# A change to a kernel

A Trainium2 kernel in Tile. Each change is traced through the code before it is run; then its result is given, and at the end why.

## The inputs

From the reference program:

~~~python
D_MODEL = 1024
BATCH = 1
SEQ = 512
DEPTH = 2
N_META = 16
CHUNK = 64
EPS = 1e-6
HG_HEADS = 4
HG_DIM = 128
HG_WIDTH = HG_HEADS * HG_DIM
RET_HEADS = 4
RET_DK = 32
RET_DV = 64
RET_QK_WIDTH = RET_HEADS * RET_DK
RET_V_WIDTH = RET_HEADS * RET_DV
ROPE_BASE = 10000.0
LRU_WIDTH = 256
LRU_BLOCKS = 4
LRU_BLOCK = LRU_WIDTH // LRU_BLOCKS
LRU_CONV = 4
LRU_C = 8.0
D_MIX = HG_WIDTH + RET_V_WIDTH + LRU_WIDTH
IN_SIZES = (HG_WIDTH, HG_WIDTH, HG_WIDTH, HG_WIDTH,
            RET_QK_WIDTH, RET_QK_WIDTH, RET_V_WIDTH, RET_V_WIDTH,
            LRU_WIDTH, LRU_WIDTH)
IN_COLS = sum(IN_SIZES)
IN_SPLITS = tuple(int(s) for s in np.cumsum(IN_SIZES)[:-1])
D_FF = 2816
FFN_CONV = 3
N_MIXERS = 2
N_ATTN_LAYERS = (DEPTH + 1) // 2
N_GMLP_LAYERS = DEPTH // 2
DIFF_HEADS = 8
DIFF_HEAD_DIM = D_MODEL // DIFF_HEADS // 2
DIFF_V_DIM = 2 * DIFF_HEAD_DIM
DIFF_QK_WIDTH = DIFF_HEADS * 2 * DIFF_HEAD_DIM
DIFF_V_WIDTH = DIFF_HEADS * DIFF_V_DIM
Q_BLOCK = 128
GMLP_GROUPS = 8
def setup_inputs(seed=0):
    out = dict(first_inputs(seed))
    for name, value in second_inputs(seed + 1).items():
        if name != "x":
            out[name + "_2"] = value
    return out
def setup_inputs(seed=0):
    import zlib
    import numpy as np
    out = dict(_drawn_inputs(seed))
    spreads = {}
    factors = {'lru_gate_a_b': 6.231, 'lru_gate_i_b': 4.59}
    for name, (base, spread) in spreads.items():
        noise = np.random.default_rng([zlib.crc32(name.encode()), seed]).standard_normal(out[name].shape)
        drawn = base * np.exp(spread * noise) if base else spread * noise
        out[name] = __import__('jax').numpy.asarray(drawn.astype(out[name].dtype))
    for name, factor in factors.items():
        out[name] = (out[name] * factor).astype(out[name].dtype)
    return out
~~~

## The kernel

This version passes the check below. Parts that the changes do not touch are left out, as marked.

~~~python
import math
from contextlib import ExitStack
import numpy as np
import concourse.bass as bass
import concourse.tile as tile
from concourse import mybir
F32 = mybir.dt.float32
F32R = mybir.dt.float32r
AF = mybir.ActivationFunctionType
ALU = mybir.AluOpType
AX = mybir.AxisListType
PSUM = bass.MemoryType.PSUM
P = 128
D = 1024
KD = D // P
T1 = 528
T2 = 512
NMETA = 16
FF = 2816
KF = FF // P
DEPTH = 2
EPS = 1e-6
LNEPS = 1e-5
FGROUPS = ((0, 6), (6, 14), (14, 22))
LEVELS = (32, 16, 8, 4, 2, 1)
TP = 576
LAM0 = 0.8 - 0.6 * math.exp(-0.3 * 0)
TABLES = {
# ... lines 29 to 32 left out
def _w1_order():
    order = []
    for h in range(4):
        order += [("f", h, 4 + h), ("q", h, h), ("v", h, 8 + h)]
    order += [("lx", 0, 22), ("lx", 1, 23), ("rq", 0, 16), ("rk", 0, 17), ("rv", 0, 18), ("rv", 1, 19)]
    order += [("hg", h, 12 + h) for h in range(4)]
    order += [("ly", 0, 24), ("ly", 1, 25), ("rg", 0, 20), ("rg", 1, 21)]
    return order
W1_ORDER = _w1_order()
_COLS = {}
# ... lines 43 to 57 left out
NCOLS = _layout_cols()
class WStream:
    RAW = 3
    SPLIT = 4
    HALF = 4 * P
    def __init__(self, nc, pool):
        self.nc, self.pool = nc, pool
        self.items, self.halves = [], []
        self.raw, self.sp = {}, {}
        self.n_dma = self.n_split = self.i = 0
    def add(self, key, ap):
        n = ap.shape[1]
        for a in range(0, n, self.HALF):
            self.halves.append((len(self.items), a, min(n, a + self.HALF)))
        self.items.append((key, ap, len(self.halves)))
    def _dma(self, upto):
        while self.n_dma < min(upto, len(self.items)):
            ap = self.items[self.n_dma][1]
            t = self.pool.tile([P, 2 * self.HALF], F32, tag="raw", name="wraw", bufs=self.RAW)
            self.nc.sync.dma_start(t[:, 0:ap.shape[1]], ap)
            self.raw[self.n_dma] = t
            self.n_dma += 1
    def prime(self):
        self._dma(self.RAW)
    def _split(self, upto):
        while self.n_split < min(upto, len(self.halves)):
            u, a, b = self.halves[self.n_split]
            self._dma(u + self.RAW)
            t, n = self.raw[u], b - a
            hi = self.pool.tile([P, self.HALF], F32R, tag="hi", name="whi", bufs=self.SPLIT)
            lo = self.pool.tile([P, self.HALF], F32R, tag="lo", name="wlo", bufs=self.SPLIT)
            self.nc.scalar.activation(out=hi[:, 0:n], in_=t[:, a:b], func=AF.Copy)
            self.nc.vector.tensor_tensor(lo[:, 0:n], t[:, a:b], hi[:, 0:n].bitcast(F32), ALU.subtract)
            self.sp[self.n_split] = (hi, lo, n // P)
            self.n_split += 1
    def get(self, key):
        u = self.halves[self.i][0]
        k, _, end = self.items[u]
        assert k == key, (k, key)
        while self.i < end:
            i = self.i
            self.i += 1
            self._split(i + self.SPLIT - 1)
            yield self.sp.pop(i)
class Model:
    def __init__(self, tc, io, stop=None):
        assert set(self.MERGE) == set(range(KD))
        self.tc, self.nc, self.io, self.stop = tc, tc.nc, io, stop
        self.pending_norm = None
        self.budget = 0.0
        self.table, self.table_load, self.table_users = None, None, []
    def col(self, name, j=0):
        c, n = _COLS[name]
        assert j < n
        return self.cols[:, c + j:c + j + 1]
    def tt(self, out, a, b, op):
        self.nc.vector.tensor_tensor(out, a, b, op)
    def ts(self, out, a, s1, op0, s2=None, op1=None):
        if op1 is None:
            self.nc.vector.tensor_scalar(out=out, in0=a, scalar1=s1, scalar2=None, op0=op0)
        else:
            self.nc.vector.tensor_scalar(out=out, in0=a, scalar1=s1, scalar2=s2, op0=op0, op1=op1)
    def stt(self, out, a, s, b, op0, op1):
        self.nc.vector.scalar_tensor_tensor(out=out, in0=a, scalar=s, in1=b, op0=op0, op1=op1)
    def after(self, later, earlier):
        self.tc.add_manual_dep(
            later.ins, earlier.ins.name,
            mybir.DependencyInfo(mybir.DependencyClass.NoSync, mybir.DependencyReason.DATA), reason="activation tables")
    def act(self, out, a, f, **k):
        want = TABLES.get(f)
        if want is not None and want != self.table:
            load = self.nc.scalar.preload_act_table_set(want)
            for i in self.table_users:
                self.after(load, i)
            self.table, self.table_load, self.table_users = want, load, []
        i = self.nc.scalar.activation(out=out, in_=a, func=f, **k)
        if want is not None:
            self.after(i, self.table_load)
            self.table_users.append(i)
    def mm(self, out, lhsT, rhs, start=True, stop=True, **k):
        self.nc.tensor.matmul(out, lhsT, rhs, start=start, stop=stop, **k)
    def split_scaled(self, src, gcol, hi, lo):
        self.act(hi, src, AF.Copy, scale=gcol)
        self.stt(lo, src, gcol, hi.bitcast(F32), ALU.mult, ALU.subtract)
    def split(self, src, hi, lo):
        self.act(hi, src, AF.Copy)
        self.tt(lo, src, hi.bitcast(F32), ALU.subtract)
    def unit(self, key, x):
        ps = self.new_g()
        parts = self.parts(ps)
        k, last = 0, self.ws.items[self.ws.halves[self.ws.i][0]][1].shape[1] // P - 1
        for hi, lo, n in self.ws.get(key):
            for j in range(n):
                wh, wl = hi[:, j * P:(j + 1) * P], lo[:, j * P:(j + 1) * P]
                xh, xl = x(k)
                for ww, xx, a, b in ((wh, xh, k == 0, False), (wh, xl, False, False), (wl, xh, False, k == last)):
                    for o, c in parts:
                        self.mm(o, ww, xx[:, c], start=a, stop=b)
                k += 1
            if self.budget and k <= last:
                self.advance(self.budget)
        if self.pending_norm is not None:
            f, self.pending_norm = self.pending_norm, None
            f()
        return ps
    def new_g(self):
        if self.T == T1:
            return self.psum.tile([P, 2, 512], F32, tag="g", name="g", bufs=2)
        return self.psum.tile([P, 512], F32, tag="g", name="g", bufs=4)
    def new_s(self):
        return self.psum.tile([P, 512], F32, tag="s", name="s", bufs=4)
    def hv(self, k):
        return self.h[k][:, T1 - self.T:T1]
    def parts(self, ps):
        if self.T == T1:
            return [(ps[:, 0, 0:264], slice(0, 264)), (ps[:, 1, 0:264], slice(264, 528))]
        return [(ps[:, :], slice(0, 512))]
    def pv(self, ps):
        if self.T == T1:
            return ps[:, :, 0:264]
        return ps[:, :]
    def tv(self, t, n0=0):
        v = t[:, n0:n0 + self.T]
        if self.T == T1:
            return v.rearrange("p (a b) -> p a b", a=2)
        return v
    def xg(self, k):
        return self.xhi[k], self.xlo[k]
    def prep(self, k, gname):
        T = self.T
        self.split_scaled(self.hv(k), self.col(gname, k), self.xhi[k][:, 0:T], self.xlo[k][:, 0:T])
        sq = self.np.tile([P, T1], F32, tag="sq", name="sq", bufs=1)
        if k == 0:
            self.act(self.ssq[:, 0:T], self.hv(k), AF.Square)
        else:
            self.act(sq[:, 0:T], self.hv(k), AF.Square)
            self.tt(self.ssq[:, 0:T], self.ssq[:, 0:T], sq[:, 0:T], ALU.add)
    def finish_norm(self):
        T = self.T
        if T == T1:
            pss = [self.new_s(), self.new_s()]
            parts = [(pss[0][:, 0:264], slice(0, 264)), (pss[1][:, 0:264], slice(264, 528))]
        else:
            pss = [self.new_s()]
            parts = [(pss[0][:, 0:512], slice(0, 512))]
        for o, c in parts:
            self.mm(o, self.ones_d, self.ssq[:, c])
        self.rsqrt_parts(self.rstd, parts, self.eps, EPS)
    def rsqrt_parts(self, out, parts, epscol, eps):
        n = max(c.stop for _, c in parts)
        w = self.np.tile([P, T1], F32, tag="nw", name="nw", bufs=1)
        x = self.np.tile([P, T1], F32, tag="nx", name="nx", bufs=1)
        for o, c in parts:
            self.act(out[:, c], o, AF.Ln, bias=epscol)
            self.ts(x[:, c], o, eps, ALU.add, -0.5, ALU.mult)
        self.act(out[:, 0:n], out[:, 0:n], AF.Exp, scale=-0.5)
        self.tt(w[:, 0:n], out[:, 0:n], out[:, 0:n], ALU.mult)
        self.tt(w[:, 0:n], w[:, 0:n], x[:, 0:n], ALU.mult)
        self.stt(out[:, 0:n], w[:, 0:n], 1.5, out[:, 0:n], ALU.add, ALU.mult)
    def units(self):
        io = self.io
        ws = self.ws
# ... lines 220 to 225 left out
        for l in range(DEPTH):
            self.ffn_units((1, l, 1), io["w2a_up"][l], io["w2a_down"][l])
            if l == 0:
                for h in range(8):
                    for n, kind in enumerate("qkv"):
                        ws.add((1, l, kind, h), io["wa_in"][n * 8 + h])
# ... lines 232 to 243 left out
    def ffn_seq(self):
        seq = []
        for gi, (a, b) in enumerate(FGROUPS):
            for n, f in enumerate(range(a, b)):
                seq.append(("up", f))
                if gi and n == 1:
                    seq.append(("down", gi - 1))
        seq.append(("down", len(FGROUPS) - 1))
        return seq
    def ffn_units(self, key, up, down):
        ws = self.ws
        for what, n in self.ffn_seq():
            if what == "up":
                ws.add(key + ("gate", n), up[n])
                ws.add(key + ("val", n), up[KF + n])
            else:
                a, b = FGROUPS[n]
                for m in range(KD):
                    ws.add(key + ("down", n, m), down[m][:, a * P:b * P])
    def run(self):
        tc, nc, io = self.tc, self.nc, self.io
        with ExitStack() as ctx:
            cp = ctx.enter_context(tc.tile_pool(name="const", bufs=1))
            hp = ctx.enter_context(tc.tile_pool(name="h", bufs=1))
            wp = ctx.enter_context(tc.tile_pool(name="w", bufs=1))
            self.np = ctx.enter_context(tc.tile_pool(name="norm", bufs=1))
            self.h = [hp.tile([P, T1], F32, name=f"h{k}") for k in range(KD)]
            self.xhi = [hp.tile([P, T1], F32R, name=f"xhi{k}") for k in range(KD)]
            self.xlo = [hp.tile([P, T1], F32R, name=f"xlo{k}") for k in range(KD)]
            self.ssq = hp.tile([P, T1], F32, name="ssq")
            self.rstd = hp.tile([P, T1], F32, name="rstd")
            self.cols = cp.tile([P, NCOLS], F32, name="cols")
            self.eps = cp.tile([P, 1], F32, name="eps")
            self.lneps = cp.tile([P, 1], F32, name="lneps")
            self.ones_d = cp.tile([P, P], F32, name="ones_d")
            self.ones_h = cp.tile([P, P], F32, name="ones_h")
            self.ones_b = cp.tile([P, P], F32, name="ones_b")
            self.ident = cp.tile([P, P], F32, name="ident")
            self.perm = cp.tile([P, P], F32, name="perm")
            self.tri = cp.tile([P, P], F32, name="tri")
            self.neg = cp.tile([P, P], F32, name="neg")
# ... lines 285 to 299 left out
            with tc.tile_pool(name="ps1", bufs=1, space=PSUM, reuse_waits="tile") as self.psum:
# ... lines 301 to 304 left out
            with tc.tile_pool(name="ps2", bufs=1, space=PSUM, reuse_waits="tile") as self.psum:
                self.block2()
    def dump(self):
        for k in range(KD):
            self.nc.sync.dma_start(self.io["dbg"][k][:, 0:self.T], self.hv(k))
    def phase(self, n):
        if self.stop == n:
            self.dump()
            return True
        return False
# ... lines 315 to 317 left out
        self.pending_norm = self.finish_norm
# ... lines 319 to 333 left out
    def ffn1(self, l):
        tc, nc = self.tc, self.nc
        nextg = f"norm_mix_g{l + 1}" if l + 1 < DEPTH else None
        with tc.tile_pool(name="ffn1", bufs=1, reuse_waits="tile") as fp:
            u = {}
            for kind in ("gate", "val"):
                for b in range(2):
                    u[kind, b] = fp.tile([P, 2 + T1], F32, name=f"u{kind}{b}")
                    nc.gpsimd.memset(u[kind, b][:, 0:2], 0.0)
            ghi, glo = {}, {}
            def conv(kind, f, ps):
                t = u[kind, f % 2]
                j = f + (KF if kind == "val" else 0)
                self.tt(self.tv(t, 2), self.pv(ps), self.tv(self.rstd), ALU.mult)
                y = fp.tile([P, T1], F32, tag="y" + kind, name="y", bufs=2)
                cw = f"ffn_conv_w{l}"
                self.act(y, t[:, 2:2 + T1], AF.Identity, scale=self.col(cw, 2 * 44 + j), bias=self.col(f"ffn_conv_b{l}", j))
                self.stt(y, t[:, 1:1 + T1], self.col(cw, 44 + j), y, ALU.mult, ALU.add)
                self.stt(y, t[:, 0:T1], self.col(cw, j), y, ALU.mult, ALU.add)
                return y
            for what, n in self.ffn_seq():
                if what == "up":
# ... lines 356 to 359 left out
                    ghi[n] = fp.tile([P, T1], F32R, tag="ghi", name="ghi", bufs=10)
                    glo[n] = fp.tile([P, T1], F32R, tag="glo", name="glo", bufs=10)
# ... lines 362 to 374 left out
    def prep_final(self, k):
        sq = self.np.tile([P, T1], F32, tag="sq", name="sq", bufs=1)
        if k == 0:
            self.act(self.ssq, self.h[k], AF.Square)
        else:
            self.act(sq, self.h[k], AF.Square)
            self.tt(self.ssq, self.ssq, sq, ALU.add)
    def block2(self):
        ps = self.new_s()
# ... lines 384 to 388 left out
        self.pending_norm = self.finish_norm
# ... lines 390 to 401 left out
    def ffn2(self, l, which, nextg):
        tc, nc = self.tc, self.nc
        key = (1, l, which)
        with tc.tile_pool(name="ffn2", bufs=1, reuse_waits="tile") as fp:
            ghi, glo = {}, {}
            for what, n in self.ffn_seq():
                if what == "up":
                    ps = self.unit(key + ("gate", n), self.xg)
                    yg = fp.tile([P, T2], F32, tag="yg", name="yg", bufs=3)
# ... lines 411 to 413 left out
                    yv = fp.tile([P, T2], F32, tag="yv", name="yv", bufs=3)
                    self.tt(yv, ps, self.rstd[:, 0:T2], ALU.mult)
                    self.tt(yv, yg, yv, ALU.mult)
                    ghi[n] = fp.tile([P, T2], F32R, tag="ghi", name="ghi", bufs=10)
                    glo[n] = fp.tile([P, T2], F32R, tag="glo", name="glo", bufs=10)
# ... lines 419 to 432 left out
    def start(self, gen, name):
        self.streams.append([gen, next(gen, None), name])
    def step(self, s):
        s[1] = next(s[0], None)
        if s[1] is None:
            self.streams.remove(s)
    def ready(self, s):
        return len(s[1]) < 3 or s[1][2]()
    def advance(self, budget):
        for s in list(self.streams):
            first = True
            while s[1] is not None and self.ready(s):
                kind, cost = s[1][:2]
                if (kind == "T" and not first) or (budget <= 0 and cost > 0):
                    break
                budget -= cost
                first = False
                self.step(s)
    def until(self, *flag):
        while flag not in self.flags:
            for s in list(self.streams):
                if self.ready(s):
                    self.step(s)
                    break
            else:
                raise AssertionError(flag)
    def finish_streams(self):
        while self.streams:
            self.advance(1000.0)
    def lb_setup(self):
        p = self.persist
        m, e0, e1, r = (p.tile([P, 4], F32, name=f"lbt{i}") for i in range(4))
        self.lbA, self.lbc1, self.lbc2 = (p.tile([P, 4], F32, name=f"lbc{i}") for i in range(3))
# ... lines 466 to 485 left out
        self.c8, self.nc8 = p.tile([P, 4], F32, name="c8"), p.tile([P, 4], F32, name="nc8")
        lam, e, s, s2, q = (p.tile([P, 4], F32, name=f"lrt{i}") for i in range(5))
# ... lines 488 to 491 left out
        self.act(e, e, AF.Exp, scale=-1.0)
# ... lines 493 to 505 left out
    MERGE = (0, 1, 2, 3, 6, 7, 4, 5)
    def mixer1(self, l):
        tc, nc, io = self.tc, self.nc, self.io
        self.streams = []
        self.flags = set()
        with ExitStack() as ctx:
            op = ctx.enter_context(tc.tile_pool(name="on", bufs=1, reuse_waits="tile"))
            self.on = [op.tile([P, T1], F32, name=f"on{k}") for k in range(KD)]
            mixp = tc.tile_pool(name="mix", bufs=1, reuse_waits="tile")
            self.mx = mx = mixp.__enter__()
            self.maskl = mx.tile([P, 7 * 64], F32, name="maskl")
            self.reset = mx.tile([P, TP], F32, name="reset")
            self.gw = mx.tile([P, 2, 2, P], F32, name="gw")
            nc.scalar.dma_start(self.reset, io["reset"])
            nc.scalar.dma_start(self.maskl, io["maskl"])
            self.sc = mx.tile([P, 4 * P], F32, name="sc")
            self.kz = mx.tile([P, 8 * P], F32, name="kz")
# ... lines 523 to 530 left out
            for kind, j, _ in W1_ORDER:
                ps = self.unit((0, l, kind, j), self.xg)
                if kind in "fqv":
# ... lines 534 to 537 left out
                    t = mx.tile([P, TP], F32, tag="h" + kind, name="h" + kind, bufs=2 if kind != "f" else 1)
# ... lines 539 to 544 left out
                elif kind == "lx":
                    t = mx.tile([P, 4 + T1], F32, tag="lx", name="lx", bufs=2)
# ... lines 547 to 551 left out
                elif kind in ("rq", "rk", "rv"):
                    t = mx.tile([P, T1], F32, tag=kind, name=kind, bufs=2 if kind == "rv" else 1)
# ... lines 554 to 557 left out
                else:
                    t = mx.tile([P, T1], F32, tag="gate", name="gate", bufs=2)
# ... lines 560 to 573 left out
            mp = ctx.enter_context(tc.tile_pool(name="merge", bufs=1, reuse_waits="tile"))
            mhi = [mp.tile([P, T1], F32R, name=f"mhi{k}") for k in range(KD)]
            mlo = [mp.tile([P, T1], F32R, name=f"mlo{k}") for k in range(KD)]
# ... lines 577 to 587 left out
    def two_parts(self):
        a, b = self.new_s(), self.new_s()
        return [(a[:, 0:264], slice(0, 264)), (b[:, 0:264], slice(264, 528))]
    def hgrn(self, l, hd, z, q, v):
        mx, nc = self.mx, self.nc
        def tmp(name, bufs):
            return mx.tile([P, TP], F32, tag=name, name=name, bufs=bufs)
# ... lines 595 to 598 left out
        self.act(t1, t1, AF.Exp, scale=-1.0)
        self.act(t1, t1, AF.Ln, bias=1.0)
# ... lines 601 to 616 left out
        eb, qe, kp, E = tmp("eb", 1), tmp("qe", 1), tmp("kp", 1), tmp("E", 2)
# ... lines 618 to 624 left out
        ps, ps2, ps3 = self.new_s(), self.new_s(), self.new_s()
# ... lines 626 to 631 left out
        vT = mx.tile([P, 640], F32, tag="vT", name="vT", bufs=1)
# ... lines 633 to 638 left out
        def level(m):
            E = tmp("E", 2)
            pt = mx.tile([P, TP], F32, tag=f"lev{m}", name="lev", bufs=1)
# ... lines 642 to 659 left out
        st = mx.tile([P, 8 * P], F32, tag="st", name="st", bufs=1)
# ... lines 661 to 668 left out
        sct = mx.tile([16, 16], F32, tag="sct", name="sct", bufs=1)
        for j in range(4):
# ... lines 671 to 677 left out
            mk = mx.tile([P, 7 * 64], F32, tag="mk", name="mk", bufs=1)
# ... lines 679 to 684 left out
        ps = self.new_s()
# ... lines 686 to 689 left out
        mk = mx.tile([P, 7 * 64], F32, tag="mk", name="mk", bufs=1)
# ... lines 691 to 705 left out
        sq, r = tmp("lev1", 1), tmp("lev2", 1)
# ... lines 707 to 712 left out
        for ps, c in parts:
# ... lines 714 to 717 left out
    def lru(self, l, x0, x1):
        mx, nc = self.mx, self.nc
        def tmp(m):
            return mx.tile([P, TP], F32, tag=f"lev{m}", name="lev", bufs=1)[:, 0:T1]
# ... lines 722 to 739 left out
        for c in range(2):
# ... lines 741 to 743 left out
            d = mx.tile([P, TP], F32, tag="E", name="E", bufs=2)[:, 0:T1]
# ... lines 745 to 758 left out
    def retention(self, l, rq, rk, v0, v1):
        mx, nc = self.mx, self.nc
        def tmp(name, bufs=1, n=T1):
            return mx.tile([P, n], F32, tag=name, name=name, bufs=bufs)
# ... lines 763 to 777 left out
        vt = []
# ... lines 779 to 788 left out
        for pair in range(2):
# ... lines 790 to 834 left out
            self.tt(o, o, r, ALU.mult)
            self.flags.add(("on", 4 + pair))
    def attention(self, l):
        tc, nc = self.tc, self.nc
        self.streams, self.flags = [], set()
        with tc.tile_pool(name="attn", bufs=1, reuse_waits="tile") as self.mx:
            mx = self.mx
            ohi = [mx.tile([P, T2], F32R, name=f"ohi{k}") for k in range(KD)]
            olo = [mx.tile([P, T2], F32R, name=f"olo{k}") for k in range(KD)]
            self.attn_setup()
            self.budget = 4.0
            raw = {}
            for h in range(8):
                for kind in "qkv":
                    ps = self.unit((1, l, kind, h), self.xg)
                    if kind == "q" and h >= 3:
                        self.until("a", h - 3)
                    t = mx.tile([P, T2], F32, tag="a" + kind, name="a" + kind, bufs=3)
                    self.tt(t, ps, self.rstd[:, 0:T2], ALU.mult)
                    raw[kind] = t
                    if kind == "v":
                        self.start(self.diff_head(raw["q"], raw["k"], raw["v"], ohi[h], olo[h], h), f"a{h}")
                    self.advance(4.0)
            self.finish_streams()
            self.budget = 0.0
            for m in range(KD):
                ps = self.unit((1, l, "aout", m), lambda k: (ohi[k], olo[k]))
                self.tt(self.hv(m), ps, self.hv(m), ALU.add)
                self.prep(m, f"ffn2_norm{l}")
            self.pending_norm = self.finish_norm
    def attn_setup(self):
        mx = self.mx
        self.lam = mx.tile([P, 1], F32, name="lam")
        self.gq = mx.tile([P, 1], F32, name="gq")
        self.gs = mx.tile([P, 1], F32, name="gs")
        pr = mx.tile([P, 2], F32, name="lampr")
        ones = mx.tile([P, P], F32, name="ones")
        self.nc.vector.memset(ones, 1.0)
        self.ts(self.gq, self.col("q_norm"), 64 ** -0.5, ALU.mult)
        self.ts(self.gs, self.col("subln"), 1.0 - LAM0, ALU.mult)
        self.tt(pr[:, 0:1], self.col("lamq1"), self.col("lamk1"), ALU.mult)
        self.tt(pr[:, 1:2], self.col("lamq2"), self.col("lamk2"), ALU.mult)
        ps = self.new_s()
        self.mm(ps[:, 0:2], ones, pr)
        self.act(pr, ps[:, 0:2], AF.Exp)
        self.tt(self.lam, pr[:, 1:2], pr[:, 0:1], ALU.subtract)
        self.ts(self.lam, self.lam, -LAM0, ALU.add)
    def diff_head(self, q, k, v, ohi, olo, h):
        mx, nc = self.mx, self.nc
        def tmp(name, bufs=2, n=T2):
            return mx.tile([P, n], F32, tag=name, name=name, bufs=bufs)
        yield "V", 0.1, lambda: h < 2 or ("qk", h - 1) in self.flags
        sq, sk = tmp("sq"), tmp("sk")
        self.act(sq, q, AF.Square)
        self.act(sk, k, AF.Square)
        yield "T", 5.2
        p1, p2, p3 = self.new_s(), self.new_s(), self.new_s()
        self.mm(p1, self.ones_b, sq)
        self.mm(p2, self.ones_b, sk)
        for j in range(4):
            nc.tensor.transpose(p3[:, j * P:(j + 1) * P], v[:, j * P:(j + 1) * P], self.ident)
        vT = tmp("vT", 3)
        self.act(vT, p3, AF.Copy)
        self.rsqrt_parts(sq, [(p1[:, :], slice(0, 512))], self.eps, EPS)
        self.stt(q, q, self.gq, sq, ALU.mult, ALU.mult)
        self.rsqrt_parts(sk, [(p2[:, :], slice(0, 512))], self.eps, EPS)
        self.stt(k, k, self.col("k_norm"), sk, ALU.mult, ALU.mult)
        self.flags.add(("qk", h))
        o = tmp("ao", 3)
        aTs = {}
        def scores(i):
            L = (i + 1) * P
            ps = (self.new_s(), self.new_s())
            for c in range(2):
                r = slice(64 * c, 64 * c + 64)
                self.mm(ps[c][:, 0:L], q[r, i * P:L], k[r, 0:L])
            return ps
        def softmax(i, ps):
            L = (i + 1) * P
            m, zz = tmp("am", 4, 2), tmp("az", 4, 2)
            p = (tmp("p0", 2), tmp("p1", 2))
            for c in range(2):
                self.tt(ps[c][:, i * P:L], ps[c][:, i * P:L], self.neg, ALU.add)
                nc.vector.tensor_reduce(out=m[:, c:c + 1], in_=ps[c][:, 0:L], op=ALU.max, axis=AX.X)
            self.ts(m, m, -1.0, ALU.mult)
            for c in range(2):
                self.act(p[c][:, 0:L], ps[c][:, 0:L], AF.Exp, bias=m[:, c:c + 1], accum_out=zz[:, c:c + 1])
            nc.vector.reciprocal(zz, zz)
            self.tt(zz[:, 1:2], zz[:, 1:2], self.lam, ALU.mult)
            self.ts(p[1][:, 0:L], p[1][:, 0:L], zz[:, 1:2], ALU.mult)
            self.stt(p[0][:, 0:L], p[0][:, 0:L], zz[:, 0:1], p[1][:, 0:L], ALU.mult, ALU.add)
            return p[0]
        def trans(i, a):
            ps = self.new_s()
            for j in range(i + 1):
                nc.tensor.transpose(ps[:, j * P:(j + 1) * P], a[:, j * P:(j + 1) * P], self.ident)
            aT = tmp("aT")
            self.act(aT[:, 0:(i + 1) * P], ps[:, 0:(i + 1) * P], AF.Copy)
            return aT
        def ov(i, aT):
            ps = self.new_s()
            for j in range(i + 1):
                self.mm(ps[:, 0:P], vT[:, j * P:(j + 1) * P], aT[:, j * P:(j + 1) * P], j == 0, j == i)
            self.act(o[:, i * P:(i + 1) * P], ps[:, 0:P], AF.Copy)
        a, aT = {}, {}
        for i in range(6):
            yield "T", 2.5 if i < 4 else 0.1
            if 2 <= i:
                ov(i - 2, aT[i - 2])
            if 1 <= i < 5:
                aT[i - 1] = trans(i - 1, a[i - 1])
            if i < 4:
                ps = scores(i)
            if i < 4:
                a[i] = softmax(i, ps)
        so = tmp("so")
        self.act(so, o, AF.Square)
        yield "T", 3.2
        p1 = self.new_s()
        self.mm(p1, self.ones_h, so)
        self.rsqrt_parts(so, [(p1[:, :], slice(0, 512))], self.eps, EPS)
        self.stt(o, o, self.gs, so, ALU.mult, ALU.mult)
        self.split(o, ohi, olo)
        self.flags.add(("a", h))
    def gmlp(self, l):
        tc, nc, io = self.tc, self.nc, self.io
        self.streams, self.flags = [], set()
        with tc.tile_pool(name="gmlp", bufs=1, reuse_waits="tile") as self.mx:
            mx = self.mx
            bv = mx.tile([P, 2 * D], F32, name="bv")
            wT = mx.tile([P, 8, P], F32, name="wT")
            wsum = mx.tile([P, 8, P], F32, name="wsum")
            bs = mx.tile([P, 8, P], F32, name="bs")
            ones = mx.tile([P, P], F32, name="gones")
# ... lines 969 to 972 left out
            vt = [mx.tile([P, 2 * D], F32, name=f"vt{n}") for n in range(4)]
            st = [mx.tile([P, 4, 6], F32, name=f"st{n}") for n in range(4)]
            self.rtok = mx.tile([P, 4], F32, name="rtok")
            self.tt(wT, wT, self.tri.rearrange("p (g t) -> p g t", g=1).to_broadcast([P, 8, P]), ALU.mult)
            for half in range(2):
                ps = self.new_s()
                self.mm(ps, ones, wT[:, 4 * half:4 * half + 4, :].rearrange("p g t -> p (g t)"))
                self.act(wsum[:, 4 * half:4 * half + 4, :].rearrange("p g t -> p (g t)"), ps, AF.Copy)
            for n in range(4):
                pss = [(self.new_g if n % 2 == 0 else self.new_s)() for _ in range(4)]
                for kp in range(4):
                    for kk, (wh, wl, _) in enumerate(self.ws.get((1, l, "gv", n, kp))):
                        k = 2 * kp + kk
                        for t in range(4):
                            c = slice(t * P, (t + 1) * P)
                            self.mm(pss[t], self.xhi[k][:, c], wh, k == 0, False)
                            self.mm(pss[t], self.xlo[k][:, c], wh, False, False)
                            self.mm(pss[t], self.xhi[k][:, c], wl, False, k == 7)
                    if n == 0 and kp == 1:
                        self.pending_norm()
                        self.pending_norm = None
                        self.token_rstd()
                c = slice(n * 512, (n + 1) * 512)
                for t in range(4):
                    self.stt(vt[t][:, c], pss[t], self.rtok[:, t:t + 1], bv[:, c], ALU.mult, ALU.add)
# ... lines 998 to 1000 left out
            def spatial():
                for t in range(4):
                    yield "V", 0.8
                    mv, r, nm = (mx.tile([P, n], F32, tag="ln" + str(i), name="ln", bufs=2) for i, n in enumerate((2, 1, 1)))
                    nc.vector.bn_aggr(out=mv, in_=st[t])
                    w, x = (mx.tile([P, 1], F32, tag="lw" + str(i), name="lw", bufs=2) for i in range(2))
                    self.act(r, mv[:, 1:2], AF.Ln, bias=self.lneps)
                    self.act(r, r, AF.Exp, scale=-0.5)
                    self.ts(x, mv[:, 1:2], LNEPS, ALU.add, -0.5, ALU.mult)
                    self.tt(w, r, r, ALU.mult)
                    self.tt(w, w, x, ALU.mult)
                    self.stt(r, w, 1.5, r, ALU.add, ALU.mult)
                    self.stt(nm, mv[:, 0:1], -1.0, r, ALU.mult, ALU.mult)
                    self.act(vt[t], vt[t], AF.Identity, scale=r, bias=nm)
                for j in range(16):
# ... lines 1016 to 1020 left out
                    tb = mx.tile([P, P], F32, tag="tb", name="tb", bufs=2)
                    s = mx.tile([P, T2], F32, tag="sg", name="sg", bufs=2)
# ... lines 1023 to 1026 left out
                    ghi[j] = mx.tile([P, T2], F32R, tag="ghi", name="ghi", bufs=9)
                    glo[j] = mx.tile([P, T2], F32R, tag="glo", name="glo", bufs=9)
                    self.split(s, ghi[j], glo[j])
            self.start(spatial(), "s")
            def out(half):
                while 8 * half + 7 not in ghi:
                    self.advance(100.0)
                for m in range(KD):
                    ps = self.unit((1, l, "gout", half, m), lambda k: (ghi[8 * half + k], glo[8 * half + k]))
                    if half == 0:
                        self.stt(self.hv(m), ps, self.col("gmlp_b_out", m), self.hv(m), ALU.add, ALU.add)
                    else:
                        self.tt(self.hv(m), ps, self.hv(m), ALU.add)
                        self.prep(m, f"ffn2_norm{l}")
            for half in range(2):
                for j in range(8 * half, 8 * half + 8):
                    ps = self.unit((1, l, "gu", j), self.xg)
                    u = mx.tile([P, T2], F32, tag="u", name="u", bufs=8)
# ... lines 1045 to 1050 left out
    def gcol(self, which, j):
        return self.col("ln_g" if which == "g" else "ln_b", j)
    def token_rstd(self):
        mx = self.mx
        ps = self.new_s()
        for t in range(4):
            self.mm(ps[:, t:t + 1], self.ssq[:, t * P:(t + 1) * P], self.ones_d[:, 0:1])
        w, x = (mx.tile([P, 4], F32, name=f"tr{i}") for i in range(2))
        r = self.rtok
        self.act(r, ps[:, 0:4], AF.Ln, bias=self.eps)
        self.act(r, r, AF.Exp, scale=-0.5)
        self.ts(x, ps[:, 0:4], EPS, ALU.add, -0.5, ALU.mult)
        self.tt(w, r, r, ALU.mult)
        self.tt(w, w, x, ALU.mult)
        self.stt(r, w, 1.5, r, ALU.add, ALU.mult)
def _tiles(w, order=None):
    K, N = w.shape
    a = w.reshape(K // P, P, N // P, P).transpose(2, 1, 0, 3).reshape(N // P, P, K)
    return a if order is None else a[order]
def _cols_of(v):
    return np.asarray(v).reshape(-1, P).T
def _twice(v):
    v = np.asarray(v).reshape(-1)
    return np.concatenate([v, v]).reshape(P, 1)
def _padded(v):
    v = np.asarray(v).reshape(-1)
    return np.concatenate([v, np.zeros(P - v.size, v.dtype)]).reshape(P, 1)
def host_arrays(i):
# ... lines 1079 to 1091 left out
    a["wa_in"] = _tiles(i["attn_w_in_2"][0])
# ... lines 1093 to 1095 left out
    a["wg_v"] = g[:, 2 * D:].reshape(4, 2, P, 4, 512).transpose(3, 0, 2, 1, 4).reshape(4, 4, P, 1024)
# ... lines 1097 to 1131 left out
    ident = np.eye(P, dtype=f)
# ... lines 1133 to 1136 left out
    ones_b = (p[:, None] // 64 == p[None, :] // 64).astype(f) / f(64)
# ... lines 1138 to 1160 left out
def body(tc, io, stop=None, **flags):
    m = Model(tc, io, stop)
    for n, v in flags.items():
        setattr(m, n, v)
    with tc.tile_pool(name="persist", bufs=1) as m.persist:
        m.run()
def kernel(**inputs):
    import concourse.bacc as _bacc
    import concourse.tile as _tile
    from concourse.bass_utils import run_bass_kernel_spmd as _run
    nc = _bacc.Bacc("TRN2", target_bir_lowering=False, num_devices=1)
    arrays = host_arrays({n: np.asarray(v) for n, v in inputs.items()})
    io = {n: nc.dram_tensor(n, a.shape, F32, kind="ExternalInput").ap() for n, a in arrays.items()}
    io["out"] = nc.dram_tensor("out", (KD, P, T2), F32, kind="ExternalOutput").ap()
    with _tile.TileContext(nc) as tc:
        body(tc, io)
    r = _run(nc, [arrays], core_ids=[0])
    return np.ascontiguousarray(r.results[0]["out"].reshape(D, T2).T)[None]
~~~

## The check

Each version is built for the chip and then run in the instruction-level simulator with its race detector on. The run must end, and the outputs must be finite and agree with the reference within bounds. A version can fail by a data race, a semaphore race, a deadlock, NaN or inf, wrong values, a read of memory that it has not written, or a refusal by the build. The simulator fills memory that was never written with NaN and refuses most reads of bytes that still belong to an earlier tile. Tile gives a tile its slot at its first write; tiles of one tag take their slots in the order in which the code first writes them, while other ready work may be reordered; a deadlock over slots is found when the kernel is built.

## Change 1, to the kernel above

~~~diff
--- before.py
+++ after.py
@@ -226,9 +226,10 @@
         for l in range(DEPTH):
             self.ffn_units((1, l, 1), io["w2a_up"][l], io["w2a_down"][l])
             if l == 0:
-                for h in range(8):
+                for g in range(2):
                     for n, kind in enumerate("qkv"):
-                        ws.add((1, l, kind, h), io["wa_in"][n * 8 + h])
+                        for kp in range(4):
+                            ws.add((1, l, kind, g, kp), io["wa_in"][2 * n + g, kp])
                 for m in range(KD):
                     ws.add((1, l, "aout", m), io["wa_out"][m])
             else:
@@ -450,12 +451,8 @@
                 self.step(s)
     def until(self, *flag):
         while flag not in self.flags:
-            for s in list(self.streams):
-                if self.ready(s):
-                    self.step(s)
-                    break
-            else:
-                raise AssertionError(flag)
+            assert self.streams
+            self.advance(1000.0)
     def finish_streams(self):
         while self.streams:
             self.advance(1000.0)
@@ -834,6 +831,32 @@
             self.rsqrt_parts(r, parts, self.eps, EPS)
             self.tt(o, o, r, ALU.mult)
             self.flags.add(("on", 4 + pair))
+    def tok_chunk(self, keys, new):
+        pss = [new() for _ in range(4)]
+        k = 0
+        for n, key in enumerate(keys):
+            for wh, wl, _ in self.ws.get(key):
+                for t in range(4):
+                    c = slice(t * P, (t + 1) * P)
+                    self.mm(pss[t], self.xhi[k][:, c], wh, k == 0, False)
+                    self.mm(pss[t], self.xlo[k][:, c], wh, False, False)
+                    self.mm(pss[t], self.xhi[k][:, c], wl, False, k == KD - 1)
+                k += 1
+            if n == 1 and self.pending_norm is not None:
+                f, self.pending_norm = self.pending_norm, None
+                f()
+            if self.budget:
+                self.advance(self.budget)
+        return pss
+    def small_rsqrt(self, out, ms, eps, epscol, scale=1.0):
+        n = out.shape[1]
+        x, w = (self.np.tile([P, 8], F32, tag=f"sr{i}", name="sr", bufs=4)[:, 0:n] for i in range(2))
+        self.act(out, ms, AF.Ln, bias=epscol, scale=scale)
+        self.ts(x, ms, -0.5 * scale, ALU.mult, -0.5 * eps, ALU.add)
+        self.act(out, out, AF.Exp, scale=-0.5)
+        self.tt(w, out, out, ALU.mult)
+        self.tt(w, w, x, ALU.mult)
+        self.stt(out, w, 1.5, out, ALU.add, ALU.mult)
     def attention(self, l):
         tc, nc = self.tc, self.nc
         self.streams, self.flags = [], set()
@@ -841,20 +864,40 @@
             mx = self.mx
             ohi = [mx.tile([P, T2], F32R, name=f"ohi{k}") for k in range(KD)]
             olo = [mx.tile([P, T2], F32R, name=f"olo{k}") for k in range(KD)]
+            self.rtok = mx.tile([P, 4], F32, name="rtok")
             self.attn_setup()
             self.budget = 4.0
-            raw = {}
-            for h in range(8):
+            self.pending_norm = self.token_rstd
+            for g in range(2):
+                qk, rq, vt = {}, [], []
                 for kind in "qkv":
-                    ps = self.unit((1, l, kind, h), self.xg)
-                    if kind == "q" and h >= 3:
-                        self.until("a", h - 3)
-                    t = mx.tile([P, T2], F32, tag="a" + kind, name="a" + kind, bufs=3)
-                    self.tt(t, ps, self.rstd[:, 0:T2], ALU.mult)
-                    raw[kind] = t
+                    pss = self.tok_chunk([(1, l, kind, g, kp) for kp in range(4)], self.new_g)
+                    if g and kind == "q":
+                        self.until("tr", 3)
+                    for t in range(4):
+                        r = self.rtok[:, t:t + 1]
+                        x = mx.tile([P, 512], F32, tag="a" + kind, name="a" + kind, bufs=8 if kind == "v" else 4)
+                        self.act(x, pss[t], AF.Copy, scale=r)
+                        if kind == "v":
+                            vt.append(x)
+                            continue
+                        sq = mx.tile([P, 512], F32, tag="p1", name="sq", bufs=2)
+                        ss, rr = (mx.tile([P, 8], F32, tag=f"ss{kind}{i}", name="ss", bufs=8) for i in range(2))
+                        self.act(sq, x, AF.Square)
+                        nc.vector.tensor_reduce(out=ss, in_=sq.rearrange("p (g d) -> p g d", d=64), op=ALU.add, axis=AX.X)
+                        self.small_rsqrt(rr, ss, EPS, self.eps, 1.0 / 64)
+                        if kind == "k":
+                            v = x.rearrange("p (g d) -> p g d", d=64)
+                            self.tt(v, v, rr.rearrange("p (g d) -> p g d", d=1).to_broadcast([P, 8, 64]), ALU.mult)
+                        else:
+                            rq.append(rr)
+                        qk.setdefault(kind, []).append(x)
+                    if kind == "k":
+                        for j in range(4):
+                            h = 4 * g + j
+                            self.start(self.diff_head(h, j, qk["q"], qk["k"], rq, vt, ohi[h], olo[h]), f"a{h}")
                     if kind == "v":
-                        self.start(self.diff_head(raw["q"], raw["k"], raw["v"], ohi[h], olo[h], h), f"a{h}")
-                    self.advance(4.0)
+                        self.flags.add(("v", g))
             self.finish_streams()
             self.budget = 0.0
             for m in range(KD):
@@ -879,46 +922,38 @@
         self.act(pr, ps[:, 0:2], AF.Exp)
         self.tt(self.lam, pr[:, 1:2], pr[:, 0:1], ALU.subtract)
         self.ts(self.lam, self.lam, -LAM0, ALU.add)
-    def diff_head(self, q, k, v, ohi, olo, h):
+    def diff_head(self, h, j, qs, ks, rq, vt, ohi, olo):
         mx, nc = self.mx, self.nc
+        hc = slice(j * P, (j + 1) * P)
         def tmp(name, bufs=2, n=T2):
             return mx.tile([P, n], F32, tag=name, name=name, bufs=bufs)
-        yield "V", 0.1, lambda: h < 2 or ("qk", h - 1) in self.flags
-        sq, sk = tmp("sq"), tmp("sk")
-        self.act(sq, q, AF.Square)
-        self.act(sk, k, AF.Square)
-        yield "T", 5.2
-        p1, p2, p3 = self.new_s(), self.new_s(), self.new_s()
-        self.mm(p1, self.ones_b, sq)
-        self.mm(p2, self.ones_b, sk)
-        for j in range(4):
-            nc.tensor.transpose(p3[:, j * P:(j + 1) * P], v[:, j * P:(j + 1) * P], self.ident)
-        vT = tmp("vT", 3)
-        self.act(vT, p3, AF.Copy)
-        self.rsqrt_parts(sq, [(p1[:, :], slice(0, 512))], self.eps, EPS)
-        self.stt(q, q, self.gq, sq, ALU.mult, ALU.mult)
-        self.rsqrt_parts(sk, [(p2[:, :], slice(0, 512))], self.eps, EPS)
-        self.stt(k, k, self.col("k_norm"), sk, ALU.mult, ALU.mult)
-        self.flags.add(("qk", h))
-        o = tmp("ao", 3)
-        aTs = {}
+        yield "T", 0.0, lambda: h < 6 or ("a", h - 6) in self.flags
+        qT, kT = tmp("qT", 6), tmp("kT", 6)
+        for src, dst, g in ((qs, qT, self.gq), (ks, kT, self.col("k_norm"))):
+            ps = self.new_s()
+            for t in range(4):
+                nc.tensor.transpose(ps[:, t * P:(t + 1) * P], src[t][:, hc], self.ident)
+            self.act(dst, ps, AF.Copy, scale=g)
+        self.flags.add(("tr", h))
+        o = so = None
         def scores(i):
             L = (i + 1) * P
             ps = (self.new_s(), self.new_s())
             for c in range(2):
                 r = slice(64 * c, 64 * c + 64)
-                self.mm(ps[c][:, 0:L], q[r, i * P:L], k[r, 0:L])
+                self.mm(ps[c][:, 0:L], qT[r, i * P:L], kT[r, 0:L])
             return ps
         def softmax(i, ps):
             L = (i + 1) * P
-            m, zz = tmp("am", 4, 2), tmp("az", 4, 2)
-            p = (tmp("p0", 2), tmp("p1", 2))
+            m, zz = tmp("am", 6, 2), tmp("az", 6, 2)
+            r = rq[i][:, 2 * j:2 * j + 2]
+            p = (tmp("p0", 4), tmp("p1", 2))
             for c in range(2):
                 self.tt(ps[c][:, i * P:L], ps[c][:, i * P:L], self.neg, ALU.add)
                 nc.vector.tensor_reduce(out=m[:, c:c + 1], in_=ps[c][:, 0:L], op=ALU.max, axis=AX.X)
-            self.ts(m, m, -1.0, ALU.mult)
+            self.stt(m, m, -1.0, r, ALU.mult, ALU.mult)
             for c in range(2):
-                self.act(p[c][:, 0:L], ps[c][:, 0:L], AF.Exp, bias=m[:, c:c + 1], accum_out=zz[:, c:c + 1])
+                self.act(p[c][:, 0:L], ps[c][:, 0:L], AF.Exp, scale=r[:, c:c + 1], bias=m[:, c:c + 1], accum_out=zz[:, c:c + 1])
             nc.vector.reciprocal(zz, zz)
             self.tt(zz[:, 1:2], zz[:, 1:2], self.lam, ALU.mult)
             self.ts(p[1][:, 0:L], p[1][:, 0:L], zz[:, 1:2], ALU.mult)
@@ -926,35 +961,41 @@
             return p[0]
         def trans(i, a):
             ps = self.new_s()
-            for j in range(i + 1):
-                nc.tensor.transpose(ps[:, j * P:(j + 1) * P], a[:, j * P:(j + 1) * P], self.ident)
-            aT = tmp("aT")
+            for b in range(i + 1):
+                nc.tensor.transpose(ps[:, b * P:(b + 1) * P], a[:, b * P:(b + 1) * P], self.ident)
+            aT = tmp("aT", 3)
             self.act(aT[:, 0:(i + 1) * P], ps[:, 0:(i + 1) * P], AF.Copy)
             return aT
-        def ov(i, aT):
+        def ov(i, aT, o, so):
             ps = self.new_s()
-            for j in range(i + 1):
-                self.mm(ps[:, 0:P], vT[:, j * P:(j + 1) * P], aT[:, j * P:(j + 1) * P], j == 0, j == i)
-            self.act(o[:, i * P:(i + 1) * P], ps[:, 0:P], AF.Copy)
+            for b in range(i + 1):
+                self.mm(ps[:, 0:P], aT[:, b * P:(b + 1) * P], vt[b][:, hc], b == 0, b == i)
+            oc = slice(i * P, (i + 1) * P)
+            self.act(o[:, oc], ps[:, 0:P], AF.Copy)
+            sq = tmp("osq", 2, P)
+            self.act(sq, ps[:, 0:P], AF.Square, accum_out=so[:, i:i + 1])
         a, aT = {}, {}
         for i in range(6):
-            yield "T", 2.5 if i < 4 else 0.1
+            yield "T", 2.0 if i < 4 else 0.1, lambda: h < 3 or ("a", h - 3) in self.flags if i < 2 else ("v", h // 4) in self.flags and (h < 2 or ("a", h - 2) in self.flags)
+            if i == 2:
+                o, so = tmp("ao", 2), tmp("so", 2, 4)
             if 2 <= i:
-                ov(i - 2, aT[i - 2])
+                ov(i - 2, aT[i - 2], o, so)
             if 1 <= i < 5:
                 aT[i - 1] = trans(i - 1, a[i - 1])
             if i < 4:
-                ps = scores(i)
-            if i < 4:
-                a[i] = softmax(i, ps)
-        so = tmp("so")
-        self.act(so, o, AF.Square)
-        yield "T", 3.2
-        p1 = self.new_s()
-        self.mm(p1, self.ones_h, so)
-        self.rsqrt_parts(so, [(p1[:, :], slice(0, 512))], self.eps, EPS)
-        self.stt(o, o, self.gs, so, ALU.mult, ALU.mult)
-        self.split(o, ohi, olo)
+                a[i] = softmax(i, scores(i))
+        yield "T", 1.5
+        ro = tmp("ro", 2, 4)
+        self.small_rsqrt(ro, so, EPS, self.eps, 1.0 / P)
+        ov_ = o.rearrange("p (i e) -> p i e", e=P)
+        self.tt(ov_, ov_, ro.rearrange("p (i e) -> p i e", e=1).to_broadcast([P, 4, P]), ALU.mult)
+        yield "T", 0.7
+        ps = self.new_s()
+        for i in range(4):
+            nc.tensor.transpose(ps[:, i * P:(i + 1) * P], o[:, i * P:(i + 1) * P], self.ident)
+        self.act(ohi, ps, AF.Copy, scale=self.gs)
+        self.stt(olo, ps, self.gs, ohi.bitcast(F32), ALU.mult, ALU.subtract)
         self.flags.add(("a", h))
     def gmlp(self, l):
         tc, nc, io = self.tc, self.nc, self.io
@@ -978,20 +1019,13 @@
                 ps = self.new_s()
                 self.mm(ps, ones, wT[:, 4 * half:4 * half + 4, :].rearrange("p g t -> p (g t)"))
                 self.act(wsum[:, 4 * half:4 * half + 4, :].rearrange("p g t -> p (g t)"), ps, AF.Copy)
+            norm = self.pending_norm
+            def both():
+                norm()
+                self.token_rstd()
+            self.pending_norm = both
             for n in range(4):
-                pss = [(self.new_g if n % 2 == 0 else self.new_s)() for _ in range(4)]
-                for kp in range(4):
-                    for kk, (wh, wl, _) in enumerate(self.ws.get((1, l, "gv", n, kp))):
-                        k = 2 * kp + kk
-                        for t in range(4):
-                            c = slice(t * P, (t + 1) * P)
-                            self.mm(pss[t], self.xhi[k][:, c], wh, k == 0, False)
-                            self.mm(pss[t], self.xlo[k][:, c], wh, False, False)
-                            self.mm(pss[t], self.xhi[k][:, c], wl, False, k == 7)
-                    if n == 0 and kp == 1:
-                        self.pending_norm()
-                        self.pending_norm = None
-                        self.token_rstd()
+                pss = self.tok_chunk([(1, l, "gv", n, kp) for kp in range(4)], self.new_g if n % 2 == 0 else self.new_s)
                 c = slice(n * 512, (n + 1) * 512)
                 for t in range(4):
                     self.stt(vt[t][:, c], pss[t], self.rtok[:, t:t + 1], bv[:, c], ALU.mult, ALU.add)
@@ -1003,13 +1037,7 @@
                     yield "V", 0.8
                     mv, r, nm = (mx.tile([P, n], F32, tag="ln" + str(i), name="ln", bufs=2) for i, n in enumerate((2, 1, 1)))
                     nc.vector.bn_aggr(out=mv, in_=st[t])
-                    w, x = (mx.tile([P, 1], F32, tag="lw" + str(i), name="lw", bufs=2) for i in range(2))
-                    self.act(r, mv[:, 1:2], AF.Ln, bias=self.lneps)
-                    self.act(r, r, AF.Exp, scale=-0.5)
-                    self.ts(x, mv[:, 1:2], LNEPS, ALU.add, -0.5, ALU.mult)
-                    self.tt(w, r, r, ALU.mult)
-                    self.tt(w, w, x, ALU.mult)
-                    self.stt(r, w, 1.5, r, ALU.add, ALU.mult)
+                    self.small_rsqrt(r, mv[:, 1:2], LNEPS, self.lneps)
                     self.stt(nm, mv[:, 0:1], -1.0, r, ALU.mult, ALU.mult)
                     self.act(vt[t], vt[t], AF.Identity, scale=r, bias=nm)
                 for j in range(16):
@@ -1055,18 +1083,14 @@
         ps = self.new_s()
         for t in range(4):
             self.mm(ps[:, t:t + 1], self.ssq[:, t * P:(t + 1) * P], self.ones_d[:, 0:1])
-        w, x = (mx.tile([P, 4], F32, name=f"tr{i}") for i in range(2))
-        r = self.rtok
-        self.act(r, ps[:, 0:4], AF.Ln, bias=self.eps)
-        self.act(r, r, AF.Exp, scale=-0.5)
-        self.ts(x, ps[:, 0:4], EPS, ALU.add, -0.5, ALU.mult)
-        self.tt(w, r, r, ALU.mult)
-        self.tt(w, w, x, ALU.mult)
-        self.stt(r, w, 1.5, r, ALU.add, ALU.mult)
+        self.small_rsqrt(self.rtok, ps[:, 0:4], EPS, self.eps)
 def _tiles(w, order=None):
     K, N = w.shape
     a = w.reshape(K // P, P, N // P, P).transpose(2, 1, 0, 3).reshape(N // P, P, K)
     return a if order is None else a[order]
+def _wide(w):
+    n = w.shape[1] // 512
+    return w.reshape(4, 2, P, n, 512).transpose(3, 0, 2, 1, 4).reshape(n, 4, P, 1024)
 def _cols_of(v):
     return np.asarray(v).reshape(-1, P).T
 def _twice(v):
@@ -1089,11 +1113,11 @@
     a["w2a_down"] = np.stack([_tiles(i["ffn1_w_down_2"][l]) for l in range(2)])
     a["w2b_up"] = np.stack([_tiles(i["ffn2_w_gate_up_2"][l]) for l in range(2)])
     a["w2b_down"] = np.stack([_tiles(i["ffn2_w_down_2"][l]) for l in range(2)])
-    a["wa_in"] = _tiles(i["attn_w_in_2"][0])
+    a["wa_in"] = _wide(i["attn_w_in_2"][0])
     a["wa_out"] = _tiles(i["attn_w_out_2"][0])
     g = np.asarray(i["gmlp_w_in_2"][0])
     a["wg_u"] = _tiles(g[:, :2 * D])
-    a["wg_v"] = g[:, 2 * D:].reshape(4, 2, P, 4, 512).transpose(3, 0, 2, 1, 4).reshape(4, 4, P, 1024)
+    a["wg_v"] = _wide(g[:, 2 * D:])
     a["wg_out"] = _tiles(i["gmlp_w_out_2"][0]).reshape(KD, P, 2, D).transpose(0, 2, 1, 3)
     c = {}
     for l in range(2):
~~~

### Trace

1. The diff in order.
   - `units`: the attention input becomes 24 items `(1,l,kind,g,kp)` from `wa_in[2*n+g, kp]`.
   - `until`: calls `advance(1000.0)` in place of single steps.
   - `tok_chunk`: four PSUM tiles, token-major.
   - `small_rsqrt`: tags `sr0`, `sr1`, 4 bufs, in the norm pool.
   - `attention`: tags `aq`/`ak` 4 bufs, `av` 8, `p1` shared, `ssq0/1` and `ssk0/1` 8.
   - `diff_head`: `qT`/`kT` 6, `p0` 4, `aT` 3, `ao` 2, `so`/`ro`/`osq` 2, new gates.
   - `gmlp` and `token_rstd`: moved onto the two helpers.
   - `_wide`: host layout of `wa_in` and `wg_v`.

2. Weight stream. `_wide` on the [1024, 3072] matrix gives n = 6 and shape (6,4,128,1024). Element [c,kp,p,kk*512+e] is row (2kp+kk)*128+p, column 512c+e. Query groups are c = 0,1, keys 2,3, values 4,5, which equals `2*n + g`. Each item is 1024 wide, so `get` yields two 512-wide halves, and k in `tok_chunk` runs 0..7. The adds go g, then kind, then kp, and `attention` consumes them in that order, so `assert k == key` holds. `wg_v` comes out identical to the old expression.

3. `tok_chunk` matmuls. The stationary operand is `xhi[k][:, c]`, 128×128. The moving operand is `wh`, 128×512, and the output is one bank of 512 fp32. Start is set only for the first product at k=0; stop is on the last product at k=7. Each t has its own bank, so no accumulation group clears another's bits. The four `g` tiles are the whole tag; the ACT copies with `scale=r` free them before the next chunk. Streams called from inside use only `s`.

4. Is `rtok` written before `act(x, pss[t], AF.Copy, scale=r)`? `self.pending_norm = self.token_rstd` fires at n == 1 of the first chunk, well before evacuation. `finish_norm` is dropped here. `rstd` has no printed reader left in `attention`, and it is reinstalled after `aout`. In `gmlp`, `both` runs the stored norm and then `token_rstd`, as before. That leaves no unwritten operand.

5. `small_rsqrt`. Ln takes scale*ms+eps, and x = -0.5(scale*ms+eps). Then w = y²x and out = (w+1.5)y, the same Newton step. Sums over 64 use 1/64, sums over 128 use 1/P. `out` is never `ms` in any call. x and w die inside the call, so four slots suffice.

6. Numbers. Key groups of 64 are scaled on DVE by a [P,8,1] view broadcast to [P,8,64]; sizes match. Queries stay unscaled: the transposed copy applies `gq` per feature, and `r = rq[i][:, 2*j:2*j+2]` supplies the token factor for halves 2j and 2j+1. m = -max*r, and Exp takes scale r with bias m. Since r > 0 the maximum is preserved. The mask is added before scaling; its value is in a left-out part, but the diagonal keeps each row's maximum finite. `ov` contracts keys with lhsT `aT` and rhs `vt[b][:, hc]`, giving queries × e. The squares go to `so[:, i:i+1]`, all four columns being filled at i = 2..5. The final transposes return features × tokens, and `gs` is then per partition. The old loop variable j is renamed b in `trans` and `ov`; `hc` and r use the head's j.

7. Stream trips. Heads 0..3 start after the key chunk. In the group-0 value chunk, the first advance runs four zero-cost steps, setting tr 0..3. The second runs heads 0,1 at i=0 (4.0 spent). The third runs them at i=1. In the fourth, heads 0,1 wait on ("v",0), head 2 runs i=0 and head 3 waits on ("a",0). `vt` is a shared list, filled before the v flag is added, so `vt[b]` exists at i=2. The lambda parses as (h<3 or a) if i<2 else (v and ...). Its i is the suspended frame's current value.

8. Can slots deadlock? `qT`/`kT`: a(h-6) bounds live heads to six. At most three heads hold work from i=0 on, because of a(h-3). Each holds one `p0` (4 slots) and one `aT` (3), since `ov` precedes `trans`, which precedes `softmax`. `ao`/`so` are made at i=2 behind a(h-2), so two live. `aq` slots return because `until("tr", 3)` precedes the second group's writes, and the key chunk comes later still. `av` 8 and `ssq1` 8 cover both groups. `p1` is consumed on the spot in both uses. `s` peaks at two inside `scores`. Program order is therefore feasible.

9. Does the new `until` spin? Head 0 is always ready once v is set, and tr 3 is already present when called in `attention`. Calls in `mixer1` are in left-out lines. There it advances all streams, as `finish_streams` does, under the same readiness lambdas. Nothing printed contradicts that.

10. Legality. The `olo` stt has one PSUM input and writes SBUF. ACT and DVE read that bank in sequence through the `ohi` dependency. AF.Copy with a pointer scale already occurs in `split_scaled`. The transposes are fp32 with an fp32 identity. No GpSimd instruction touches PSUM.

11. Space in bytes per partition.
   - Attention: ohi/olo 32768, aq/ak/av 32768, qT/kT 24576, p0 8192, p1 4096, aT 6144, ao 4096, osq 1024, ss tags 1024, rest about 708. Sum 115396.
   - Elsewhere: h/xhi/xlo 50688, ssq/rstd 4224, weights 28672, norm 6592, const squares 3584, eps columns 64 padded. Sum 93824.
   - Together 209220 before `cols`, persist and padding.

   The Trainium skill's SBUF page leaves about 208 KiB, 212992. That leaves 3772. The two conv tables take 352 columns; with norms and biases about 540 columns is plausible, about 2160 bytes. The printed persist tiles add about 450 and padding about 550. `_layout_cols` and part of `run` are left out, so the total cannot be fixed; it appears to fit by several hundred bytes. The printed `gmlp` tiles alone reach about 112512 in the passing kernel, so the growth over that peak is at most about 2.9 KB.

12. Weighing. No ordering, value or slot fault was found. The riskiest new access is the overwrite of `aq` slots by group 1, closed by `self.until("tr", 3)`; for `vt[b]` the closing line is the ("v", h // 4) gate. The remaining doubt is the SBUF total, a possible build refusal, with the hidden `until` callers next. The forecast is a pass.

Verdict before the run: it passes the check (chance of passing: 75 in 100).

### Result

The version passed the check.

## Why change 1 passed

A near version deadlocked:

~~~text
DeadlockException: Deadlock detected!
Tile ao_18967 (needed by I-19569, InstActivation from kernel.py::133) is waiting for a slot of tag 'ao' (without tag= or offset=, a tile's tag is its name) of pool 'attn' (bufs=2); all of that tag's slots are held by ao_18935, ao_18951.
Tile s_19756 (needed by I-19758, InstMatmult from kernel.py::138) is waiting for a slot of tag 's' (without tag= or offset=, a tile's tag is its name) of pool 'ps2' (bufs=4); all of that tag's slots are held by s_19567, s_19596, s_19743, s_19755.
[cut]
~~~

From that version to this one (the hunks that bear on the fault; 6 others are left out):

~~~diff
--- before.py
+++ after.py
@@ -937,6 +935,6 @@
                 nc.tensor.transpose(ps[:, t * P:(t + 1) * P], src[t][:, hc], self.ident)
             self.act(dst, ps, AF.Copy, scale=g)
-        o = tmp("ao", 2)
-        so = tmp("so", 2, 4)
+        self.flags.add(("tr", h))
+        o = so = None
         def scores(i):
             L = (i + 1) * P
@@ -979,13 +977,13 @@
         a, aT = {}, {}
         for i in range(6):
-            yield "T", 2.0 if i < 4 else 0.1, lambda: i < 2 or ("v", h // 4) in self.flags
+            yield "T", 2.0 if i < 4 else 0.1, lambda: h < 3 or ("a", h - 3) in self.flags if i < 2 else ("v", h // 4) in self.flags and (h < 2 or ("a", h - 2) in self.flags)
+            if i == 2:
+                o, so = tmp("ao", 2), tmp("so", 2, 4)
             if 2 <= i:
-                ov(i - 2, aT[i - 2])
+                ov(i - 2, aT[i - 2], o, so)
             if 1 <= i < 5:
                 aT[i - 1] = trans(i - 1, a[i - 1])
             if i < 4:
                 a[i] = softmax(i, scores(i))
-            if i == 3:
-                self.flags.add(("qk", h))
         yield "T", 1.5
         ro = tmp("ro", 2, 4)
~~~

The tightest place is tag `ao`, with two slots, while `diff_head` streams interleave. By the rule given with the check, tiles of one tag take slots in the order of their first writes. The first write of `o` is the `AF.Copy` in `ov`. A third head's copy can proceed only once an earlier head's last reads of `o`, the four final transposes, can run.

In the near version the loop gate was `lambda: i < 2 or ("v", h // 4) in self.flags`. Nothing in that gate held back a third head's `ov` until an older head had finished. The message shows `ao_18967`, needed by I-19569, an activation, waiting on `ao_18935` and `ao_18951`. `s_19756` waits as well, with all four `s` slots held. Likely `s_19567` is the `ov` result that I-19569 should evacuate, and the older heads' finishing matmuls need `s` slots behind it.

The new gate adds `h < 2 or ("a", h - 2) in self.flags` from i = 2 on. `("a", h - 2)` is set only after that head's last read of `o`, so even heads share one live `ao` and odd heads the other. Moving `tmp("ao", 2)` to i == 2 changes no slot by itself, since a slot comes at the first write. The other gates were changed in the same edit; no run isolates one.

On a chip. No chip run of this version is shown, and a pass in the simulator leaves that open.

The trace in hindsight. The forecast was right. Step 8 decided it: "`ao`/`so` are made at i=2 behind a(h-2), so two live" is the bound the near version lacked. Step 11 has one false bound: "at most about 2.9 KB". It compares 115396 with 112512 and omits the new `sr0`/`sr1` slots, 256 bytes. With the old `rtok`, `ln`, `lw` and `tr` tiles counted on the other side (96 bytes), growth is 3044 bytes before padding. Its other sums, 93824 and 209220, recount correctly. The `cols` size was a guess over left-out lines, as were the `until` callers in step 9 and the mask value in step 6; the pass settles all three doubts for this build and simulator.

To carry over. When several interleaved streams share a tag and can together hold more of its tiles across a `yield` than it has slots, check that each stream's first write to that tag is gated on a flag set after the last read by the stream whose slot it will take; moving only the `tile()` call does not do this.
